# A change to a kernel

A Trainium2 kernel in raw Bass. Each change is traced through the code before it is run; then its result is given, and at the end why.

## The inputs

From the reference program:

~~~python
D_MODEL = 1024
BATCH = 1
SEQ = 1024
DEPTH = 1
PLE_DIM = 256
MLA_HEADS = 8
QK_NOPE = 64
QK_ROPE = 32
V_HEAD = 64
Q_LORA = 384
KV_LORA = 256
ROPE_THETA = 10000.0
Q_BLOCK = 128
SSM_WIDTH = 512
SSM_GROUP = 16
SSM_GROUPS = SSM_WIDTH // SSM_GROUP
SSM_STATE = 64
DT_MIN = 1e-3
DT_MAX = 1e-1
D_FF = 2816
LN_EPS = 1e-5
RMS_EPS = 1e-6
ALPHA = (2.0 * DEPTH) ** 0.25
BETA = (8.0 * DEPTH) ** -0.25
MLA_WIDTH = MLA_HEADS * V_HEAD
SPLIT_POINTS = (Q_LORA,
                Q_LORA + KV_LORA,
                Q_LORA + KV_LORA + QK_ROPE,
                Q_LORA + KV_LORA + QK_ROPE + SSM_WIDTH,
                Q_LORA + KV_LORA + QK_ROPE + SSM_WIDTH + D_MODEL)
IN_COLS = Q_LORA + KV_LORA + QK_ROPE + SSM_WIDTH + 2 * D_MODEL
_first_inputs = first_inputs
_narrow_inputs = first_inputs
CTX_LEN = 256
GRID_W = 64
N_MIXERS = 4
BRANCH_W = D_MODEL // 2
MIX_W = N_MIXERS * BRANCH_W
HEAD_DIM = 64
N_HEADS_A = BRANCH_W // HEAD_DIM
A_CONV = 4
RG_C = 8.0
B_CONV = 3
def setup_inputs(seed=0):
    out = dict(first_inputs(seed))
    for name, value in second_inputs(seed + 1).items():
        if name != "x":
            out[name + "_2"] = value
    return out
def setup_inputs(seed=0):
    import zlib
    import numpy as np
    out = dict(_drawn_inputs(seed))
    spreads = {}
    factors = {'ctx_2': 64.0,
     'c_ctx_2': 64.0,
     'mod_b_2': 8.0,
     'norm_g_2': 8.0,
     'a_wr_2': 64.0,
     'a_br_2': 64.0,
     'a_wi_2': 52.696,
     'a_bi_2': 64.0,
     'a_lam_2': 40.088,
     'b_conv_2': 3.737,
     'c_conv_2': 25.252,
     'c_ln_g_2': 200.0,
     'c_ln_b_2': 200.0,
     'c_pw_2': 7.765,
     'c_pw_b_2': 200.0,
     'd_w_2': 4.682,
     'd_b_2': 200.0,
     'd_scale_2': 31.169,
     'a_conv_2': 8.0}
    for name, (base, spread) in spreads.items():
        noise = np.random.default_rng([zlib.crc32(name.encode()), seed]).standard_normal(out[name].shape)
        drawn = base * np.exp(spread * noise) if base else spread * noise
        out[name] = __import__('jax').numpy.asarray(drawn.astype(out[name].dtype))
    for name, factor in factors.items():
        out[name] = (out[name] * factor).astype(out[name].dtype)
    return out
~~~

## The kernel

This version passes the check below. Parts that the changes do not touch are left out, as marked.

~~~python
import itertools
import numpy as np
import concourse.bass as bass
from concourse import mybir
from concourse.alu_op_type import AluOpType as ALU
F32 = mybir.dt.float32
F32R = mybir.dt.float32r
I32 = mybir.dt.int32
ACT = mybir.ActivationFunctionType
AX = mybir.AxisListType
ALPHA = 2.0 ** 0.25
LN_EPS = 1e-5
# ... lines 13 to 23 left out
class Signal:
    def __init__(self, sem, step):
        self.sem, self.step, self.n, self.at, self.strict = sem, step, 0, {}, False
    def inc(self, *event):
        self.n += self.step
        self.at[event] = self.n
        return self.sem, self.step
    def same(self, *event):
        self.at[event] = self.n
# ... lines 33 to 37 left out
    def wait_ge(self, *events):
        for sem, value in events:
            if value > self.seen.get(sem.name, 0):
                self.seen[sem.name] = value
                self.do.wait_ge(sem, value)
class Silent:
    def wait_ge(self, *a, **k):
        return self
# ... lines 46 to 50 left out
        self.n, self.at, self.ends, self.slot, self.before = n, 0, {}, {}, {}
# ... lines 52 to 56 left out
    def take(self, use, *ends):
        i = self.at % self.n
        self.at += 1
        self.slot[use], self.before[use] = i, self.ends.get(i, ())
        self.ends[i] = ends
        return i
# ... lines 63 to 68 left out
    def take(self):
        self.taken += 1
        return self.taken - 1
# ... lines 72 to 88 left out
def half(h):
    return slice(512 * h, 512 * h + 512)
# ... lines 91 to 95 left out
def build(nc, t, plan):
# ... lines 97 to 102 left out
    mm = signal("matmul_done", 1)
    ac = signal("activation_done", 1)
    ve = signal("vector_done", 1)
# ... lines 106 to 108 left out
    def dma(name):
        return signal("dma_" + name, 16)
# ... lines 111 to 123 left out
    XS = at("XS", 88, [128, 2, 8, 1024], F32R)
    XSf = at("XSf", 88, [128, 2, 8, 1024], F32)
# ... lines 126 to 194 left out
    RW = at("RW", 168, [128, 6, 1024], F32)
# ... lines 196 to 204 left out
    EPS = {LN_EPS: COLB[:, 312:313], RMS_EPS: COLB[:, 313:314]}
# ... lines 206 to 210 left out
    DX2, DC = scratch("DX2", (128, 8, 1024)), scratch("DC", (16, 128, 1024))
# ... lines 212 to 215 left out
    def blk(u, c, w=128):
        return WS[:, u % NSPLIT, 0, c:c + w], WS[:, u % NSPLIT, 1, c:c + w]
    def raw(u, c=0, w=1024):
        return RAW[:, u % NRAW, c:c + w]
    def loaded(u):
        return dma(f"unit{u % NRAW}")(u)
    def bank(*use):
        return PS[:, banks.slot.get(use, 0), :]
    def tmp(*use):
# ... lines 225 to 230 stand in the diff
        if name == "ln4":
            return SQ[k][:]
        return XSf[:, 0, k, half(h)]
    def var_bank(name, h):
        return bank(name, "var", h) if name in LNS else bank("sq", name, h)
    def out_part(p):
        return slice(0, 512) if p == 0 else slice(256 + 256 * p, 512 + 256 * p)
    def held_part(p):
        return HELD[:, 0, :] if p == 0 else HELD[:, 1, 256 * p - 256:256 * p]
# ... lines 240 to 265 left out
    def cat_use(row, h):
        name = ("za", "zb", "cp", "zd")[row // 4]
        return name, row % 4, h
    def cat_in(row, h):
        return stored(*cat_use(row, h))
    def tensor(e):
# ... lines 272 to 285 left out
        def release(u):
            w.left.add(u)
            mm.same("unit", u)
        def product8(u, h, use, tag, pair=xs_pair, beside=False, within=False):
# ... lines 290 to 292 left out
            for k in range(8):
                if within and k == 4:
                    hook()
                e.wait_ge(ac("xs", tag, k, h), ve("xs", tag, k, h))
# ... lines 297 to 413 left out
        def latents():
            us = {i: w.take() for i in (1, 2, 0, 3, 4, 5)}
            for n, (i, h) in enumerate(LATENTS):
# ... lines 417 to 421 left out
                for k in range(8):
                    if k == 4 and n in (0, 2):
                        hook()
                    e.wait_ge(ac("xs", "ln1", k, h), ve("xs", "ln1", k, h))
# ... lines 426 to 435 left out
        def u_rows():
            us = [w.take() for _ in range(4)]
            for p in range(2):
                rows = range(4 * p, 4 * p + 4)
                for s in rows:
                    banks.take(("ub", s), (ac, "uk", s))
                for j, u in enumerate(us):
                    e.wait_ge(w_hi(u), w_lo(u))
                    for k in (2 * j, 2 * j + 1):
                        for h in range(2):
                            e.wait_ge(ac("xs", "ln1", k, h), ve("xs", "ln1", k, h))
                    for s in rows:
# ... lines 448 to 450 left out
                        for q in range(2):
                            x = XS[:, :, 2 * j + q, :].rearrange("p a (n s) -> p a s n", s=8)
# ... lines 453 to 458 left out
        def taps(c):
            def pair(rows, d_, gp, q0, q1):
                tables = CA[(c + 1) % 2]
                return [(BB[rows, r, 16 * d_ + gp, :], tables[rows, d_, r, gp - 4 * c, q0:q1, :].rearrange("p q c -> p (q c)"))
                        for r in range(2)]
            for j2 in range(2):
# ... lines 465 to 469 left out
                for par, use in enumerate(uses):
                    rows, ps, items = slice(64 * par, 64 * par + 64), bank(*use)[0:16], []
                    for j in range(2):
                        gp, o = 4 * c + 2 * j2 + j, 256 * j
                        items += group(ps[:, o + 112:o + 240], pair(rows, 0, gp, 0, 8), last=False)
                        items += group(ps[:, o + 112:o + 128], pair(rows, 1, gp, 8, 9), first=False)
                        items += group(ps[:, o:o + 112], pair(rows, 1, gp, 1, 8))
# ... lines 477 to 531 left out
        def state_outputs():
            for g8 in range(4):
# ... lines 534 to 538 left out
                for par, use in enumerate(uses):
                    rows, items = slice(64 * par, 64 * par + 64), []
                    for j in range(4):
                        gp, pairs = 4 * g8 + j, []
                        for r in range(2):
                            pairs.append((S[rows, gp, r, :], CZ[g8][0][rows, r, j, :]))
                            pairs.append((S[rows, 16 + gp, r, :], CZ[g8][1][rows, r, j, :]))
# ... lines 546 to 611 left out
        def attention():
# ... lines 613 to 638 left out
            def heads_v(b, i):
# ... lines 640 to 646 left out
                for j in range(2):
                    rows = slice(256 * i + 128 * j, 256 * i + 128 * j + 128)
                    pairs = [((CKV[:, 0, k, rows], CKV[:, 1, k, rows]), blk(uv, 512 * k + 256 * b, 256)) for k in range(2)]
# ... lines 650 to 708 left out
            mm.same("att_end")
# ... lines 710 to 748 left out
        def embed():
# ... lines 750 to 752 left out
            for n, (m, h) in enumerate(EMBED):
                us = first if n < 12 else again
                up_ = us["ab"[m // 4]]
# ... lines 756 to 785 left out
        def first_planes():
# ... lines 787 to 789 left out
            for h in range(2):
                for i, (u, (name, sig, end)) in enumerate(zip(us, names)):
# ... lines 792 to 794 left out
                    for k in range(8):
                        if k == 4 and h == 0 and i < 2:
                            next(steps)
                        e.wait_ge(ac("xs", "h", k, h), ve("xs", "h", k, h))
# ... lines 799 to 804 left out
        def mixer():
# ... lines 806 to 825 left out
            for m in range(4):
                plane(m, ("zc", ac, "zc"))
        def c_norm():
# ... lines 829 to 831 left out
                e.wait_ge(ve("ones"), ve("cvs", 3, h), *banks.free(use))
                mms([(bank(*use), ones[:], HELD[:, h, :], True, True)]).then_inc(*mm.inc(*use))
            def squared(h):
                use = ("sq", "c", h)
                banks.take(use, (ac, "rs", "c", h))
                e.wait_ge(ve("cq", h, 3), *banks.free(use))
                mms([(bank(*use), ones[:], tmp("sq", "c", h, 0), True, True)]).then_inc(*mm.inc("sq", "c", h, 3))
            for h in range(2):
                mean(h)
            yield
# ... lines 842 to 848 stand in the diff
                for m in ms:
                    u = w.take()
                    for h in range(2):
                        use = ("ab", m, h)
                        banks.take(use, (ve, *use))
                        product8(u, h, use, "ab", beside=True)
                    release(u)
            side = c_norm()
            ab_pass((0, 5, 6, 7))
            for j in range(2):
# ... lines 859 to 883 left out
            for m in range(8):
                use = ("co", m, 0)
                banks.take(use, (ve, *use))
                product(us[m // 2], 512 * (m % 2), 4, XS[:, 0], XS[:, 1], 0, use, ac("cr", 3), ve("cr", 3))
# ... lines 888 to 905 left out
            for p in (1, 2):
                for m in range(4):
# ... lines 908 to 910 left out
                    mms(group3(bank(*use)[:, 0:256], [(blk(u, 512 * (m % 2) + 128 * k), (XS[:, 0, k, out_part(p)], XS[:, 1, k, out_part(p)]))
# ... lines 912 to 946 left out
    def scalar(e):
        d, w, side = e.do, Units(plan), iter(())
        def act(out, x, f, bias=0.0, scale=1.0):
            return d.activation(out, x, f, bias=bias, scale=scale)
# ... lines 951 to 960 left out
        def halves():
            while (n := w.next_half()) is not None:
# ... lines 963 to 965 left out
                act(WS[:, n % NSPLIT, 0, :], raw(n), ACT.Copy).then_inc(*w_hi.inc(n))
        def release(*us):
            w.left.update(us)
            halves()
# ... lines 970 to 978 left out
        def root(name, h, n, eps, var, end=None, width=512):
            use = ("rs", name, h)
            tmps.take(use, (ve, *(end or use)))
            e.wait_ge(var, ve("eps"), *tmps.free(use))
            act(tmp(*use)[:, 0:width], var_bank(name, h)[:, 0:width], ACT.Sqrt, bias=EPS[eps], scale=1.0 / n).then_inc(*ac.inc(*use))
        def norm(name, h, dead, to_xs=True):
# ... lines 985 to 992 left out
            root(name, h, 1024, LN_EPS, mm(name, "var", 7, h))
            yield
            for k in range(8 if to_xs else 0):
# ... lines 996 to 998 left out
                act(XS[:, 0, k, half(h)], X[:, k, half(h)], ACT.Identity, bias=col(name + "_b", k)).then_inc(
                    *ac.inc("xs", name, k, h))
# ... lines 1001 to 1003 left out
        def ffn(name, with_mod):
            nonlocal side
            mods = 0
            def up(fis):
                us = {fi: (w.take(), w.take()) for fi in fis}
                for h in range(2):
                    for fi in fis:
# ... lines 1011 to 1018 left out
                        act(HS[:, fi % NHS, 0, half(h)], tmp(*use2), ACT.Copy).then_inc(*ac.inc(name, "hs", fi, h))
                        if h:
                            release(*us[fi])
            def mod_unit(n):
                m, q = divmod(n, 4)
                w.left.add(w.take())
                if q == 3:
# ... lines 1026 to 1028 left out
                    act(HELD[0:4, m % 2, :], PS[0:4, 7, :], ACT.Copy).then_inc(*ac.inc("mod", m))
# ... lines 1030 to 1056 left out
            if not with_mod:
                for h in range(2):
                    for k in range(2):
                        e.wait_ge(dma("pe")("pe"))
                        act(pes(k, h)[0], HSf[:, 2 * k + h, 1, 0:512], ACT.Copy).then_inc(*ac.inc("pes", k, h))
        def latents():
            us = {i: w.take() for i in (1, 2, 0, 3, 4, 5)}
            def copy(n):
                i, h = LATENTS[n]
                e.wait_ge(mm("lat", i, h), mm("ln1", "dn", 4, 7, 1))
                act(LAT[:, i, half(h)], bank("lat", i, h), ACT.Copy).then_inc(*ac.inc("lat", i, h))
                if h:
                    release(us[i])
            def biased(h):
                for k in range(8):
                    x = X[:, k, half(h)]
                    e.wait_ge(ve("xs", "ln1", k, h), ac("xs", "ln1", k, h))
# ... lines 1074 to 1096 left out
            for h in range(2):
                root("kv", h, 256, RMS_EPS, mm("sq", "kv", h, 1), ("lat", "kv", 1, h))
# ... lines 1099 to 1103 left out
            root("q", 0, 384, RMS_EPS, mm("sq", "q", 0, 2), ("lat", "q", 2, 0))
# ... lines 1105 to 1107 left out
            root("q", 1, 384, RMS_EPS, mm("sq", "q", 1, 2), ("lat", "q", 2, 1))
        def u_rows():
            us = [w.take() for _ in range(4)]
            for s in range(8):
                e.wait_ge(mm("ub", 3, s), dma("lat")("q"))
                act(UK[:, :, s, :], bank("ub", s).rearrange("p (g c) -> p g c", c=16), ACT.Copy).then_inc(*ac.inc("uk", s))
            release(*us)
        def taps(c):
            for j2 in range(2):
                for par in range(2):
                    e.wait_ge(mm("tp", c, j2), dma(f"kmd{c % 2}")("st", c - 2, 7) if c > 1 else dma("spill_x")("x"))
                    act(TP[c % 2][:, 4 * j2 + par:4 * j2 + par + 3:2, :],
                        bank("tp", c, j2, par)[0:16].rearrange("p (g k) -> p g k", g=2)[:, :, 0:240],
                        ACT.Copy).then_inc(*ac.inc("tp", c, j2, par))
        def u_turn(g4):
            e.wait_ge(mm("ubt", g4), mm("tp", 3, 1), dma("ca1")("st", 3, 1))
            act(UB[:, 4 * g4:4 * g4 + 4, :], bank("ubt", g4).rearrange("p (g k) -> p g k", k=128), ACT.Copy).then_inc(
                *ac.inc("ubt", g4))
        def bt_turn(c):
            for i in range(2):
                e.wait_ge(mm("bt", c, i), mm("s", c - 2, 1) if c > 1 else mm("ubt", 7))
                act(BW[c % 2][:, 2 * i:2 * i + 2], bank("bt", c, i).rearrange("p (g r k) -> p g r k", r=2, k=128),
                    ACT.Copy).then_inc(*ac.inc("bt", c, i))
        def states(c):
            d_ = c // 4
            for i in range(2):
# ... lines 1134 to 1136 left out
                act(S[:, dg:dg + 2, :, 1 - d_:128 - d_], v[:, :, :, d_:127 + d_], ACT.Copy).then_inc(*ac.inc("s", c, i))
        def state_inputs():
# ... lines 1139 to 1154 left out
            for g8 in range(4):
                for par in range(2):
                    e.wait_ge(mm("zk", g8, 1))
                    act(z_part(g8, par), bank("zk", g8, par).rearrange("p (g s c) -> p g s c", s=8, c=16), ACT.Copy).then_inc(
# ... lines 1159 to 1166 left out
        def z_turns():
            for m in range(4):
                e.wait_ge(mm("zt", m, 0), mm("zs", 3))
                act(ZT[:, m, :].rearrange("p (k s) -> p s k", s=8)[:, 0:4, :],
                    bank("zt", m, 0).rearrange("p (s k) -> p s k", k=128), ACT.Copy).then_inc(*ac.inc("zt", m, 0))
                e.wait_ge(ac("zt", m, 0), ve("zt", m, 1))
                act(ZTH[:, m, :], ZT[:, m, :], ACT.Copy).then_inc(*ac.inc("zts", m))
# ... lines 1174 to 1197 left out
        def glu():
            root("cx", 0, 1024, RMS_EPS, mm("sq", "cx", 0, 7), width=256)
            for j in range(2):
                u = w.take()
                for m in (2 * j, 2 * j + 1):
                    for h in range(2):
# ... lines 1204 to 1208 left out
                        act(ZG[:, 0, m, half(h)], tmp(*use), ACT.Copy).then_inc(*ac.inc("zg", m, h))
# ... lines 1210 to 1220 left out
        def context():
            for ct in range(4):
                u = w.take()
                e.wait_ge(mm("vk", ct))
                act(VK[:, ct, 3:259], bank("vk", ct)[:, 0:256], ACT.Copy).then_inc(*ac.inc("vk", ct))
# ... lines 1226 to 1242 left out
            def split(name, dst, i0, n):
                for k in range(n):
# ... lines 1245 to 1247 left out
                    act(dst[:, 0, k, :], LR[i0 + k][:], ACT.Copy).then_inc(*ac.inc("c" + name, k))
# ... lines 1249 to 1255 left out
        def attention():
# ... lines 1257 to 1259 left out
            def q_out(hd, h):
# ... lines 1261 to 1266 left out
                act(x[0:64], PS[0:64, 6 + misc.slot.get(("hq", hd, h), 0), :], ACT.Copy).then_inc(*ac.inc("qa", hd, h))
# ... lines 1268 to 1270 left out
                act(QH[:, hd % 2, 0, half(h)], x, ACT.Copy).then_inc(*ac.inc("qh", hd, h))
                if h and hd in (2, 5, 7):
                    release(uq[(2, 5, 7).index(hd)])
            def k_out(hd, h):
# ... lines 1275 to 1277 left out
                if hd % 2:
                    e.wait_ge(ac("kf", p, h))
                    act(dst, KF[:, half(h)], ACT.Copy).then_inc(*ac.inc("kh", hd, h))
# ... lines 1281 to 1283 left out
                act(dst, ps[0:64], ACT.Copy).then_inc(*ac.inc("kh", hd, h))
                e.wait_ge(ve("kh", hd - 1, h) if hd else mm("yb", 7, 1))
                act(KF[:, half(h)], ps[64:128], ACT.Copy).then_inc(*ac.inc("kf", p, h))
                if h and hd == 6:
                    release(uk)
            def v_out(b, i):
                e.wait_ge(mm("hv", b, i), mm("val", 15) if b else mm("yb", 7, 1))
                act(VH[:, 2 * i:2 * i + 2, :, 0, :], values_bank(b, i).rearrange(
                    "p (n h d) -> p n h d", n=2, h=4), ACT.Copy).then_inc(*ac.inc("vh", b, i))
                if b and i == 3:
                    release(uv)
            def o_out(j):
# ... lines 1296 to 1299 left out
                act(OT[64 * (hd % 2):64 * (hd % 2) + 64, (hd // 2) % 2, 256 * qb:256 * qb + 256],
                    PS[0:64, 6 + misc.slot.get(("val", j), 0), 0:256], ACT.Copy).then_inc(*ac.inc("oc", j))
            def o_split(m, hs=(0, 1)):
                for h in hs:
# ... lines 1304 to 1308 left out
                    act(OTS[:, 0, m, half(h)], heads_out(m)[:, half(h)], ACT.Copy).then_inc(*ac.inc("ots", m, h))
            def turn_out(n):
                p, j, o = (n // 2) % 2, n // 2, 128 * (n % 2)
                for g in range(2):
# ... lines 1313 to 1317 left out
                    act(PT[:, p, 0, 4 * g:4 * g + 4, o:o + 128], PS[:, 4 + g, :].rearrange("p (k q) -> p k q", q=128),
                        ACT.Copy).then_inc(*ac.inc("pt", n, g))
# ... lines 1320 to 1333 left out
            for h in range(2):
                for q in range(2):
                    e.wait_ge(ve("kr0", h))
                    act(KH[64:128, q, 0, half(h)], LR[0][64:128, half(h)], ACT.Copy).then_inc(*ac.inc("kr", h, q))
            ac.same("kr")
# ... lines 1339 to 1366 left out
            ac.same("att_end")
            for i in range(NTMP):
                tmps.ends[i] = ((ac, "att_end"), (ve, "att_end"))
        def attention_rows():
            for j in range(4):
                u = w.take()
                for m in (2 * j, 2 * j + 1):
                    for h in range(2):
                        use = ("ya", m, h)
                        tmps.take(use, (ve, "xs", "mh", m, h), (ac, "xs", "mh", m, h))
                        e.wait_ge(ve("y", m, h))
                        act(MH[:, m, half(h)], tmp(*use), ACT.Copy).then_inc(*ac.inc("xs", "mh", m, h))
# ... lines 1379 to 1390 left out
        def h_part(k, h):
            use = ("hp", h, k)
            tmps.take(use, (ve, "xs", "h", k, h))
            e.wait_ge(ve("hy", k, h))
            act(XS[:, 0, k, half(h)], tmp(*use), ACT.Identity, bias=SHIFT[:, k, 0:1]).then_inc(*ac.inc("xs", "h", k, h))
# ... lines 1396 to 1404 left out
        def embed():
# ... lines 1406 to 1409 left out
            def scale_x(h):
                for k in range(8):
                    x, j = X[:, k, half(h)], 8 * LNS.index("ln3") + k
                    e.wait_ge(ac("xs", "ln3", k, h), ve("xs", "ln3", k, h), ve("ab"))
                    act(x, x, ACT.Identity, bias=AB[:, j:j + 1], scale=ALPHA).then_inc(*ac.inc("sx", k, h))
            def gate(n):
# ... lines 1416 to 1422 left out
                if n in (3, 11, 15):
                    w.left.add(us["ab"[m // 4]])
# ... lines 1425 to 1447 left out
            root("h", 0, 1024, RMS_EPS, mm("sq", "h", 0, 7))
# ... lines 1449 to 1483 left out
        def mixer():
            for ct in range(4):
                us = [w.take() for _ in range(3 if ct else 5)]
                def va_copy(h):
                    e.wait_ge(mm("va", ct, h), *va_free(ct))
                    act(VA[:, 3 + 512 * h:515 + 512 * h], bank("va", ct, h), ACT.Copy).then_inc(*ac.inc("va", ct, h))
                def first_taps():
                    for n in range(2):
                        e.wait_ge(ac("va", ct, 1), *([ve("y2", ct - 1)] if ct else spilled() + [ve("pad", "va")]))
                        act(XC[n][:], VA[:, 3 * n:3 * n + 1024], ACT.Copy, scale=col("a_conv", 16 * n + ct)).then_inc(
                            *ac.inc("xc0", n, ct))
                def dv_copy(h):
                    e.wait_ge(mm("dv", ct, h), *dv_free(ct))
                    act(DV[:, half(h)], bank("dv", ct, h), ACT.Copy).then_inc(*ac.inc("dv", ct, h))
# ... lines 1498 to 1502 left out
                def bc_copy(h):
# ... lines 1504 to 1506 left out
                    act(tmp(*use), bank(*use), ACT.Copy).then_inc(*ac.inc(*use))
# ... lines 1508 to 1525 left out
                else:
# ... lines 1527 to 1531 left out
                    root("h", 1, 1024, RMS_EPS, mm("sq", "h", 1, 7))
# ... lines 1533 to 1551 left out
                for h in range(2):
                    tmps.take(("bh", ct, h), (ve, "zbm", ct, h))
                release(w.take())
                gate_rows("zb", ct)
                gate_rows("za", ct)
                for h in range(2):
                    tmps.take(("dh", ct, h), (ve, "zdm", ct, h))
                gate_rows("zd", ct)
            for m in range(4):
                u = w.take()
# ... lines 1562 to 1568 stand in the diff
                    use = ("sq", "c", h, k)
                    tmps.take(use, (ve, "cq", h, k) if k else (mm, "sq", "c", h, 3))
# ... lines 1571 to 1602 stand in the diff
                    hook()
                    hook()
                    release(u)
            side = c_norm()
            ab_pass((0, 5, 6, 7))
            for j in range(2):
                u = w.take()
                for m in (2 * j, 2 * j + 1):
                    for h in range(2):
                        to_cat(("cp", m, h))
                release(u)
            ab_pass((1, 2))
            for k in range(4):
                e.wait_ge(dma("sg")("sg"), mm("cp", 3, 1))
                act(AC[:, 0, k, :], ACf[:, 1, k, :], ACT.Copy).then_inc(*ac.inc("ac", k))
# ... lines 1618 to 1620 left out
            for k in range(4):
                e.wait_ge(dma("rows2")("rows"))
                act(XS[:, 0, k, :], XSf[:, 1, k, :], ACT.Copy).then_inc(*ac.inc("cr", k))
# ... lines 1624 to 1637 left out
            for m in range(4, 8):
                square(m, 1, ve, "sqs", max(m, 5) - 4, 1, cols=half(1))
                if m == 4:
                    root("out", 0, 1024, RMS_EPS, mm("sq", "out", 0, 7))
# ... lines 1642 to 1644 left out
            for p in (1, 2):
                for m in range(4):
                    square(m, p, *((ve, "sqs", 4 + m, p) if m < 3 else (mm, "sq", "out", p, 7)))
                    if p == 2 and m == 1:
                        root("out", 1, 1024, RMS_EPS, mm("sq", "out", 1, 7), width=256)
            root("out", 2, 1024, RMS_EPS, mm("sq", "out", 2, 7), width=256)
        for h in range(2):
            for k in range(8):
# ... lines 1653 to 1656 left out
                act(XS[:, 0, k, half(h)], X[:, k, half(h)], ACT.Copy).then_inc(*ac.inc("xs", "x", k, h))
# ... lines 1658 to 1662 left out
        act(CHI, cvec, ACT.Copy).then_inc(*ac.inc("cvs"))
# ... lines 1664 to 1676 left out
    def vector(e):
# ... lines 1678 to 1703 left out
        def release(*us):
            w.left.update(us)
            halves()
        def low(out, x, x_hi):
            return tt(out, x, x_hi.bitcast(F32), ALU.subtract)
# ... lines 1709 to 1719 left out
        def norm(name, h, src, ready, to_xs=True):
# ... lines 1721 to 1737 left out
            def part(k):
                e.wait_ge(ac("xs", name, k, h))
                stt(XS[:, 1, k, half(h)], X[:, k, half(h)], col(name + "_b", k), XS[:, 0, k, half(h)].bitcast(F32),
                    ALU.add, ALU.subtract).then_inc(*ve.inc("xs", name, k, h))
            for k in range(8):
                x = X[:, k, half(h)]
                e.wait_ge(ve("rs", name, h), ac(name, "sq", 7, h))
                scaled = stt(x, x, col(name + "_g", k), s, ALU.mult, ALU.mult)
                if to_xs:
                    scaled.then_inc(*ve.inc(name, "y", k, h))
# ... lines 1748 to 1751 left out
                else:
                    scaled.then_inc(*ve.inc(name, "y0", k, h))
# ... lines 1754 to 1756 left out
        def scale_x(name, hs=(0, 1)):
            j = 8 * LNS.index(name)
            for h in hs:
                for k in range(8):
                    x = X[:, k, half(h)]
                    e.wait_ge(ve(*x_at[k, h]), ve("xs", name, k, h), ve("ab"))
                    ts(x, x, ALPHA, AB[:, j + k:j + k + 1], ALU.mult, ALU.add).then_inc(*ve.inc("sx", name, k, h))
                    x_at[k, h] = ("sx", name, k, h)
        def scale_first():
            for h in range(2):
                for k in range(8):
                    x = X[:, k, half(h)]
                    e.wait_ge(ve("xs", "x", k, h))
# ... lines 1770 to 1778 left out
        def ffn(name, with_mod, scale, held):
# ... lines 1780 to 1783 left out
            def up(fis):
                us = {fi: (w.take(), w.take()) for fi in fis}
                for h in range(2):
                    for fi in fis:
# ... lines 1788 to 1793 left out
                        low(HS[:, fi % NHS, 1, half(h)], tmp(*use2), HS[:, fi % NHS, 0, half(h)]).then_inc(*ve.inc(name, "hs", fi, h))
# ... lines 1795 to 1845 left out
        def latents():
# ... lines 1847 to 1875 left out
            ve.same("ssm_end")
# ... lines 1877 to 1889 left out
        def output_powers(c):
# ... lines 1891 to 1898 left out
            ve.same("ca", c)
        def input_powers(c2):
# ... lines 1901 to 1907 left out
            ve.same("bt", c2)
# ... lines 1909 to 1941 left out
        def ssm_steps():
# ... lines 1943 to 2001 left out
            e.wait_ge(ve("ln1", "y", 7, 1), ve("xs", "ln1", 7, 1))
# ... lines 2003 to 2158 left out
        def state_outputs(us):
# ... lines 2160 to 2165 left out
            for m in range(4):
# ... lines 2167 to 2170 left out
                low(ZTL[:, m, :], ZT[:, m, :], ZTH[:, m, :]).then_inc(*ve.inc("zts", m))
            release(us[15])
        def rope_k(h):
            rope = LR[0]
            e.wait_ge(dma("cs0")("cs"), dma("lr0")("lr"), ve("cxy", 7))
# ... lines 2176 to 2182 left out
        def glu():
# ... lines 2184 to 2187 left out
            for j in range(2):
                u = w.take()
                for m in (2 * j, 2 * j + 1):
                    for h in range(2):
# ... lines 2192 to 2195 left out
                        low(ZG[:, 1, m, half(h)], x, ZG[:, 0, m, half(h)]).then_inc(*ve.inc("zg", m, h))
# ... lines 2197 to 2206 left out
        def context():
# ... lines 2208 to 2210 left out
            for ct in range(4):
                u = w.take()
                for n in range(2):
# ... lines 2214 to 2220 left out
                    ve.same("kx", n, ct)
# ... lines 2222 to 2234 left out
            def split(name, dst, i0, n):
                for k in range(n):
                    e.wait_ge(ac("c" + name, k), *([ve("cq", 0)] if name == "q" and k == 2 else ()))
                    low(dst[:, 1, k, :], LR[i0 + k][:], dst[:, 0, k, :]).then_inc(*ve.inc("c" + name, k))
# ... lines 2239 to 2251 left out
            ve.same("hst")
            ssm_rows(3)
            split("q", CQ, 3, 3)
        def attention():
# ... lines 2256 to 2258 left out
            def q_out(hd, h):
                x = HELD[:, h, :]
                e.wait_ge(mm("hq", hd, h), dma("cs")("cs"))
# ... lines 2262 to 2268 left out
                low(QH[:, hd % 2, 1, half(h)], x, QH[:, hd % 2, 0, half(h)]).then_inc(*ve.inc("qh", hd, h))
                if h and hd in (2, 5, 7):
                    release(uq[(2, 5, 7).index(hd)])
            def k_out(hd, h):
                src = KF[:, half(h)] if hd % 2 else PS[0:64, 6 + misc.slot.get(("hk", hd // 2, h), 0), :]
                e.wait_ge(ac("kh", hd, h))
                low(KH[0:64, hd % 2, 1, half(h)], src, KH[0:64, hd % 2, 0, half(h)]).then_inc(*ve.inc("kh", hd, h))
                if h and hd == 6:
                    release(uk)
            def v_out(b, i):
                e.wait_ge(ac("vh", b, i))
                low(VH[:, 2 * i:2 * i + 2, :, 1, :], values_bank(b, i).rearrange(
# ... lines 2281 to 2305 left out
            def turn_out(n):
                p, o = (n // 2) % 2, 128 * (n % 2)
                for g in range(2):
                    e.wait_ge(ac("pt", n, g))
                    low(PT[:, p, 1, 4 * g:4 * g + 4, o:o + 128], PS[:, 4 + g, :].rearrange("p (k q) -> p k q", q=128),
                        PT[:, p, 0, 4 * g:4 * g + 4, o:o + 128]).then_inc(*ve.inc("pt", n, g))
            def o_split(m, hs=(0, 1)):
                for h in hs:
                    e.wait_ge(ac("ots", m, h))
                    low(OTS[:, 1, m, half(h)], heads_out(m)[:, half(h)], OTS[:, 0, m, half(h)]).then_inc(*ve.inc("ots", m, h))
            for h in range(2):
                k_out(0, h)
            for h in range(2):
                for q in range(2):
                    e.wait_ge(ac("kr", h, q))
                    low(KH[64:128, q, 1, half(h)], LR[0][64:128, half(h)], KH[64:128, q, 0, half(h)]).then_inc(*ve.inc("kr", h, q))
            ve.same("kr")
# ... lines 2323 to 2351 left out
            ve.same("att_end")
        def attention_rows():
            for j in range(4):
                u = w.take()
                for m in (2 * j, 2 * j + 1):
                    for h in range(2):
# ... lines 2358 to 2362 left out
                        e.wait_ge(ac("xs", "mh", m, h))
                        low(ML[:, m, half(h)], x, MH[:, m, half(h)]).then_inc(*ve.inc("xs", "mh", m, h))
# ... lines 2365 to 2390 left out
        def h_rows(h):
            def part(k):
                e.wait_ge(ac("xs", "h", k, h))
                stt(XS[:, 1, k, half(h)], tmp("hp", h, k), SHIFT[:, k, 0:1], XS[:, 0, k, half(h)].bitcast(F32),
                    ALU.add, ALU.subtract).then_inc(*ve.inc("xs", "h", k, h))
# ... lines 2396 to 2406 left out
        def embed():
# ... lines 2408 to 2410 left out
            def low_rows(h):
                for k in range(2):
                    hi, lo = pes(k, h)
                    e.wait_ge(ac("pes", k, h))
                    low(lo, HSf[:, 2 * k + h, 1, 0:512], hi).then_inc(*ve.inc("pes", k, h))
            def x_now(k, h):
                return ve("pe", k, h)
            def add(n):
# ... lines 2419 to 2427 left out
                if n in (3, 11, 15):
                    w.left.add(us["ab"[m // 4]])
# ... lines 2430 to 2474 left out
        def pool_rows(ct):
            own, hw_, cw = DV[:].rearrange("p (r c) -> p r c", c=64), 1 << ct, 64 + (2 << ct)
            def rows(q, a, b):
                return D[(q - 1) % 2][:].rearrange("p (r c) -> p r c", c=64)[:, 8 + a:8 + b, :]
            for q in range(ct):
                s, lo_ = 1 << q, 1 - (2 << q)
                if q:
                    e.wait_ge(ve("pr", ct, q - 1), *[po("pad", ct, j) for j in range(min(ct, 2))])
                    tt(rows(q + 1, lo_, 16 - s), rows(q, lo_, 16 - s), rows(q, lo_ + s, 16), ALU.add).then_inc(*ve.inc("prm", ct, q))
                    d.tensor_copy(rows(q + 1, 16 - s, 16), rows(q, 16 - s, 16)).then_inc(*ve.inc("pr", ct, q))
                else:
                    e.wait_ge(ac("dv", ct, 1), ve("pl", ct - 1))
                    tt(rows(1, 0, 15), own[:, 0:15, :], own[:, 1:16, :], ALU.add).then_inc(*ve.inc("prm", ct, 0))
                    d.tensor_copy(rows(1, -1, 0), own[:, 0:1, :]).then_inc(*ve.inc("pra", ct, 0))
                    d.tensor_copy(rows(1, 15, 16), own[:, 15:16, :]).then_inc(*ve.inc("pr", ct, 0))
# ... lines 2490 to 2494 left out
            if ct:
                tt(mid, rows(ct, -hw_, 16 - hw_), rows(ct, 0, 16), ALU.add).then_inc(*ve.inc("pc", ct, -1))
# ... lines 2497 to 2529 left out
        def mixer():
            for ct in range(4):
# ... lines 2532 to 2538 left out
                for n in range(2):
# ... lines 2540 to 2544 left out
                    ve.same("xc", n, ct)
# ... lines 2546 to 2552 left out
                def convolve(n):
                    for j in itertools.islice(taps, n):
# ... lines 2555 to 2561 left out
                        if j == 30:
                            ve.same("cv", ct)
                def b_taps():
                    for h in range(2):
# ... lines 2566 to 2572 left out
                        ve.same("bh", ct, h)
# ... lines 2574 to 2601 left out
                for h in range(2):
                    e.wait_ge(mm("dw", ct, h), *tmps.free(("dh", ct, h)))
                    ts(tmp("dh", ct, h), bank("dw", ct, h), col("d_b", ct), col("d_scale", ct), ALU.add, ALU.mult).then_inc(
                        *ve.inc("dw", ct, h))
                convolve(6)
                gate_rows("zd", ct, lambda h: ve("dw", ct, h), lambda h: tmp("dh", ct, h))
                convolve(31)
                if ct:
                    for h in range(2):
                        s = HELD[:, h, :]
# ... lines 2612 to 2618 stand in the diff
                ts(HELD[:, h, :], bank("cm", h), 1.0 / 512, None, ALU.mult).then_inc(*ve.inc("cm", h))
            def center(h):
                for k in range(4):
                    x = CV[:, k, half(h)]
                    e.wait_ge(ve("cm", h))
                    tt(x, x, HELD[:, h, :], ALU.subtract).then_inc(*ve.inc("cc", h, k))
            def sum_squares(h):
                s = tmp("sq", "c", h, 0)
                for k in range(1, 4):
                    e.wait_ge(ac("sq", "c", h, 0), ac("sq", "c", h, k), *([ve("cq", h, k - 1)] if k > 1 else ()))
                    tt(s, s, tmp("sq", "c", h, k), ALU.add).then_inc(*ve.inc("cq", h, k))
# ... lines 2630 to 2634 left out
                    e.wait_ge(ve("rs", "c", h), ac("sq", "c", h, 3))
                    stt(x, x, col("c_ln_g", k), HELD[:, h, :], ALU.mult, ALU.mult).then_inc(*ve.inc("cy", h, k))
            def split(h):
                for k in range(4):
                    e.wait_ge(ac("csh", h, k))
                    low(CVL[:, k, half(h)], CV[:, k, half(h)], CVH[:, k, half(h)]).then_inc(*ve.inc("csl", h, k))
            for h in range(2):
                mean(h)
            yield
# ... lines 2644 to 2652 stand in the diff
                split(h)
                yield
# ... lines 2655 to 2665 stand in the diff
                e.wait_ge(mm(*use), ve(*x_in[m, h]) if (m, h) in x_in else dma(f"x2{m}")("x"))
                stt(x, bank(*use), GATE[:, m, 0:1], x, ALU.mult, ALU.add).then_inc(*ve.inc(*use))
                x_in[m, h] = use
            def ab_pass(ms):
                for m in ms:
                    u = w.take()
                    for h in range(2):
                        hook()
                        gated_add(("ab", m, h))
# ... lines 2675 to 2677 left out
            for j in range(2):
                u = w.take()
                for m in (2 * j, 2 * j + 1):
                    for h in range(2):
                        e.wait_ge(mm("cp", m, h), ac("zc", 3, 1), *tmps.free(("cp", m, h)))
# ... lines 2683 to 2686 left out
            for k in range(4):
                e.wait_ge(ac("ac", k))
                low(AC[:, 1, k, :], ACf[:, 1, k, :], AC[:, 0, k, :]).then_inc(*ve.inc("ac", k))
# ... lines 2690 to 2696 left out
            for k in range(4):
                e.wait_ge(ac("cr", k))
                low(XS[:, 1, k, :], XSf[:, 1, k, :], XS[:, 0, k, :]).then_inc(*ve.inc("cr", k))
# ... lines 2700 to 2742 left out
            ve.same("sqs", 3, 2)
# ... lines 2744 to 2758 left out
        d.memset(EPS[LN_EPS], LN_EPS).then_inc(*ve.inc("eps0"))
        d.memset(EPS[RMS_EPS], RMS_EPS).then_inc(*ve.inc("eps"))
        for h in range(2):
            for k in range(8):
# ... lines 2763 to 2765 left out
                e.wait_ge(ac("xs", "x", k, h), dma(f"x{h}{k // 2}")("x"))
                low(XS[:, 1, k, half(h)], X[:, k, half(h)], XS[:, 0, k, half(h)]).then_inc(*ve.inc("xs", "x", k, h))
# ... lines 2768 to 2770 left out
        low(CLO, cvec, CHI).then_inc(*ve.inc("cvs"))
        e.wait_ge(dma("const")("cols"))
        ts(AB, col("ln1_b", 0, 32), ALPHA, None, ALU.mult).then_inc(*ve.inc("ab"))
# ... lines 2774 to 2794 left out
    def sync(e):
# ... lines 2796 to 2807 left out
        def store_cat(row, h, done):
            use = cat_use(row, h)
            e.wait_ge(done)
            d.dma_start(DC[row, :, half(h)], tmp(*use)).then_inc(*dma(f"cat{tmps.slot.get(use, 0)}").inc("cat", *use))
# ... lines 2812 to 2903 left out
        d.dma_start(CS0[64:128, :], t["rope"]).then_inc(*dma("cs0").inc("cs"))
# ... lines 2905 to 2922 left out
        d.dma_start(CS[64:128, :], t["rope"]).then_inc(*dma("cs").inc("cs"))
# ... lines 2924 to 2954 left out
        for ct in range(4):
# ... lines 2956 to 2958 left out
            if ct == 0:
                for q in range(4):
                    e.wait_ge(ac("ln4", "y", 2 * q + 1, 1))
                    d.dma_start(DX2[:, 2 * q:2 * q + 2, :], X[:, 2 * q:2 * q + 2, :]).then_inc(*dma(f"spill4{q}").inc("x2"))
            for row, name, n in ((4 + ct, "zbm", 7), (ct, "zam", 8), (12 + ct, "zdm", 9)):
                loads(232 + 10 * ct + n)
                for h in range(2):
                    store_cat(row, h, ve(name, ct, h))
            loads(242 + 10 * ct)
# ... lines 2968 to 2975 stand in the diff
        loads(277)
        for m in range(4):
            for h in range(2):
                store_cat(8 + m, h, ve("cp", m, h))
            if m % 2:
                loads(278 + m // 2)
        loads(282)
# ... lines 2983 to 2989 stand in the diff
        d.dma_start(XSf[:, 1, 0:4, :], DC[8:12].rearrange("k p n -> p k n")).then_inc(*dma("rows2").inc("rows"))
        loads(290)
        for p in range(3):
            for k in (1, 3, 5, 7):
                e.wait_ge(ve("fin", k, p))
                d.dma_start(t["out"].rearrange("k p n -> p k n")[:, k - 1:k + 1, out_part(p)], X[:, k - 1:k + 1, out_part(p)]).then_inc(
                    *dma(f"out{p}{k}").inc("out"))
        e.wait_ge(*[dma(f"out{p}{k}")("out") for p in range(3) for k in (1, 3, 5, 7)])
    engines = (tensor, vector, scalar, gpsimd, sync)
# ... lines 2999 to 3054 left out
def pack(i):
# ... lines 3056 to 3094 left out
    va, za, bb, bc, bv, zb, ca, cg, zc, dv, zd = slot
    for ct in range(4):
        w += [(v[ct], "split") for v in (va, dv, cg, ca, bc, bv, bb, zb, za, zd)]
    w += [(u, "split") for u in zc]
    cpw = by_m(i["c_pw_2"][0])
    wo = i["w_out_2"][0]
    ab, d4, c4 = by_m(wo[:1024]), by_m(wo[1536:]), by_m(wo[1024:1536])
    w += [(ab[m], "split") for m in (0, 5, 6, 7)]
    w += [(np.concatenate([cpw[2 * j], cpw[2 * j + 1]], axis=1), "split") for j in range(2)]
    w += [(ab[m], "split") for m in (1, 2, 3, 4)]
# ... lines 3105 to 3176 left out
~~~

## The check

Each version is built for the chip and then run in the instruction-level simulator with its race detector on. The run must end, and the outputs must be finite and agree with the reference within bounds. A version can fail by a data race, a semaphore race, a deadlock, NaN or inf, wrong values, a read of memory that it has not written, or a refusal by the build. The simulator fills memory that was never written with NaN and refuses most reads of bytes that still belong to an earlier tile.

## Change 1, to the kernel above

~~~diff
--- before.py
+++ after.py
@@ -225,6 +225,8 @@
         return TMP[:, tmps.slot.get(use, 0), :]
     def xs_pair(k, h):
         return XS[:, 0, k, half(h)], XS[:, 1, k, half(h)]
+    def ab_row(k, h):
+        return RW[:, k, half(h)] if k < 6 else XSf[:, 1, k, half(h)]
     def mh_pair(k, h):
         return MH[:, k, half(h)], ML[:, k, half(h)]
     def squares(name, k, h):
@@ -842,7 +844,6 @@
             for h in range(2):
                 yield
                 squared(h)
-                yield
         def outputs():
             nonlocal side
             def ab_pass(ms):
@@ -1562,7 +1563,13 @@
                 for h in range(2):
                     e.wait_ge(mm("zc", m, h), ve("y2", 3), ve("y3", 3), ve("zam", 3, 1))
                     act(ZC[:, m, half(h)], bank("zc", m, h), ACT.Silu).then_inc(*ac.inc("zc", m, h))
+                    if m == 3:
+                        cat_rows(h)
                 release(u)
+        def cat_rows(h):
+            for k in range(8):
+                e.wait_ge(dma("rw")("rw"), mm("zc", 3, h), *([dma(f"rows{h}")("rows")] if k > 5 else ()))
+                act(XS[:, 0, k, half(h)], ab_row(k, h), ACT.Copy).then_inc(*ac.inc("xs", "ab", k, h))
         def c_norm():
             def squared(h):
                 for k in range(4):
@@ -1571,32 +1578,25 @@
                     e.wait_ge(ve("cc", h, k), *tmps.free(use))
                     act(tmp(*use), CV[:, k, half(h)], ACT.Square).then_inc(*ac.inc(*use))
             def scaled(h):
-                root("c", h, 512, LN_EPS, mm("sq", "c", h, 3))
                 for k in range(4):
                     x = CV[:, k, half(h)]
                     e.wait_ge(ve("cy", h, k))
                     act(x, x, ACT.Silu, bias=col("c_ln_b", k)).then_inc(*ac.inc("cs", h, k))
                 for k in range(4):
-                    e.wait_ge(ac("cs", h, k), ve("xs", "ab", 5, 0))
+                    e.wait_ge(ac("cs", h, k), ve("xs", "ab", 5, 1))
                     act(CVH[:, k, half(h)], CV[:, k, half(h)], ACT.Copy).then_inc(*ac.inc("csh", h, k))
             squared(0)
-            for _ in range(3):
-                yield
+            yield
+            yield
             squared(1)
-            scaled(0)
-            for _ in range(2):
-                yield
-            scaled(1)
-            yield
+            for h in range(2):
+                root("c", h, 512, LN_EPS, mm("sq", "c", h, 3))
+                yield
+            for h in range(2):
+                scaled(h)
+                yield
         def outputs():
             nonlocal side
-            for k in range(8):
-                if k < 6:
-                    e.wait_ge(dma("rw")("rw"), mm("zc", 3, 1))
-                else:
-                    e.wait_ge(dma("rows0")("rows"))
-                act(XS[:, 0, k, :], RW[:, k, :] if k < 6 else XSf[:, 1, k, :], ACT.Copy).then_inc(*ac.inc("xs", "ab", k, 0))
-                ac.same("xs", "ab", k, 1)
             def ab_pass(ms):
                 for m in ms:
                     u = w.take()
@@ -2612,7 +2612,14 @@
                         e.wait_ge(ve("cv", ct), ve("cvs", ct - 1, h) if ct > 1 else ve("ln4", "y0", 7, h))
                         tt(s, s if ct > 1 else CV[:, 0, half(h)], CV[:, ct, half(h)], ALU.add).then_inc(*ve.inc("cvs", ct, h))
             for m in range(4):
-                release(w.take())
+                u = w.take()
+                if m < 3:
+                    release(u)
+            for h in range(2):
+                for k in range(8):
+                    e.wait_ge(ac("xs", "ab", k, h))
+                    low(XS[:, 1, k, half(h)], ab_row(k, h), XS[:, 0, k, half(h)]).then_inc(*ve.inc("xs", "ab", k, h))
+            release(u)
         def c_norm():
             def mean(h):
                 e.wait_ge(mm("cm", h))
@@ -2644,9 +2651,10 @@
             for h in range(2):
                 center(h)
             yield
+            sum_squares(0)
+            yield
+            sum_squares(1)
             for h in range(2):
-                sum_squares(h)
-                yield
                 scale(h)
                 yield
             for h in range(2):
@@ -2655,11 +2663,6 @@
         def outputs():
             nonlocal side
             x_in = {}
-            for k in range(8):
-                x = RW[:, k, :] if k < 6 else XSf[:, 1, k, :]
-                e.wait_ge(ac("xs", "ab", k, 0))
-                low(XS[:, 1, k, :], x, XS[:, 0, k, :]).then_inc(*ve.inc("xs", "ab", k, 0))
-                ve.same("xs", "ab", k, 1)
             def gated_add(use):
                 _, m, h = use
                 x = X[:, m, half(h)]
@@ -2968,8 +2971,10 @@
         e.wait_ge(*[cat_in(row, h) for row in range(6) for h in range(2)], ve("bh", 3, 1), mm("dw", 3, 1), ve("pl", 3))
         d.dma_start(RW[:], DC[0:6].rearrange("k p n -> p k n")).then_inc(*dma("rw").inc("rw"))
         loads(275)
-        e.wait_ge(*[cat_in(row, h) for row in (6, 7) for h in range(2)], mm("zc", 3, 1))
-        d.dma_start(XSf[:, 1, 6:8, :], DC[6:8].rearrange("k p n -> p k n")).then_inc(*dma("rows0").inc("rows"))
+        for h in range(2):
+            e.wait_ge(cat_in(6, h), cat_in(7, h), mm("zc", 3, h))
+            d.dma_start(XSf[:, 1, 6:8, half(h)], DC[6:8].rearrange("k p n -> p k n")[:, :, half(h)]).then_inc(
+                *dma(f"rows{h}").inc("rows"))
         e.wait_ge(ve("cv", 3), ve("xc", 1, 3), ve("zam", 3, 1), *spilled())
         for k in (0, 5, 6, 7):
             x_back(k)
@@ -2983,7 +2988,7 @@
         e.wait_ge(ve("cp", 3, 1))
         for k in (1, 2, 3, 4):
             x_back(k)
-        e.wait_ge(*[cat_in(12 + k, h) for k in range(4) for h in range(2)], ac("xs", "ab", 5, 0), ve("xs", "ab", 5, 0))
+        e.wait_ge(*[cat_in(12 + k, h) for k in range(4) for h in range(2)], ac("xs", "ab", 5, 1), ve("xs", "ab", 5, 1))
         d.dma_start(ACf[:, 1], DC[12:16].rearrange("k p n -> p k n")).then_inc(*dma("sg").inc("sg"))
         loads(286)
         e.wait_ge(*[cat_in(8 + k, h) for k in range(4) for h in range(2)], mm("ab", 4, 1))
~~~

### Trace

**Step 1. The diff, hunk by hunk.**
- New helper `ab_row(k, h)`: a half of `RW` for k < 6, a half of `XSf[:, 1, k]` for k = 6, 7.
- Tensor `c_norm`: the trailing `yield` after `squared(h)` goes.
- Scalar `mixer`: for m == 3, `cat_rows(h)` runs after each ZC activation and before `release(u)`. It writes `XS[:, 0, k, half(h)]` and increments `("xs","ab",k,h)`.
- Scalar `c_norm`: `root` leaves `scaled`, the yields move, and the CVH copy waits on `("xs","ab",5,1)`. The full-width copies leave `outputs`.
- Vector `mixer`: the last zc unit is released only after 16 half-width `low` calls.
- Vector `c_norm`: both `sum_squares` precede both `scale`. The `low` loop leaves `outputs`.
- Sync: the rows 6, 7 load splits into `rows0` and `rows1`. The `sg` load waits on (5, 1).

**Step 2. Does the split load overwrite planes still being read?** `e.wait_ge(cat_in(6, h), cat_in(7, h), mm("zc", 3, h))` guards `XSf[:, 1, 6:8, half(h)]`. `product8` takes its operand by `xs_pair(k, h)`, so the zc product for h = 0 reads columns 0..511 only. The Trainium skill (TensorE: Matmul & The Clock Gate) states that MATMULs start and complete in program order, so `mm("zc",3,0)` covers every earlier reader of half 0. The h = 1 product reads columns 512..1023, disjoint from the first load. The DRAM side reads rows 6 and 7, of which `store_cat` writes `DC[row, :, half(h)]`. Both stores of that half are awaited.

**Step 3. Who writes the bytes before each new read?** Scalar waits on `dma("rw")` for RW and adds `dma(f"rows{h}")` when k > 5. Its write to plane 0 waits on `mm("zc", 3, h)`. Vector waits on `ac("xs", "ab", k, h)` and then overwrites plane 1. For k = 6, 7 that is an in-place subtract on identical elements, after scalar's read. For k < 6 the plane 1 write inherits scalar's mm wait. The operands are in SBUF as before, now in halves. `dma("rows1")` is a new name in the printed lines; whether an unseen line uses it is not printed.

**Step 4. Removed events.** The old code used `ac.same("xs","ab",k,1)` and `ve.same(...)`. Now each of the 16 (k, h) pairs has its own increment on each engine, and `product8` awaits exactly (k, h). With h outermost, (5, 1) is the 14th increment, so it covers all twelve RW halves. `sg` waits on both engines' (5, 1). CVH waits on vector's (5, 1), and scalar's own RW reads precede that increment, which vector awaited. (5, 0) does not by itself cover half 1, but all the printed waits moved.

**Step 5. Can `cat_rows(0)` block the queue for ever?** Scalar stands before ZC(3, 1) and before releasing the last zc unit.
- `rw` waits for stores of rows 0..5, `bh`, `dw` and `pl` of ct = 3, all before the zc units.
- `rows0` needs `mm("zc",3,0)`. Tensor needs no result of `cat_rows` for it.
- Sync issues `loads(275)` first. If that needed the last zc unit's release, a cycle would close.

By the plan, zc takes four units, then four ab units, then two cpw units. `loads(277)` precedes the cp stores, so a literal numbering is off or `loads` reaches some units past it; its body and NRAW and NSPLIT are left out. A load needs the RAW slot's conversion, which needs the release of the unit NSPLIT before it. `u_rows` sweeps four units twice before release, so NSPLIT is at least 4. With the literal numbering of zc as 272..275, reach 275 + 3 = 278 and even one RAW slot, the needed conversion is 277, needing release of 273, done at m = 1. The numbering is inferred, and so is the margin.

**Step 6. Vector's late release.** Vector releases m = 0..2, then lows half 0 and half 1, then releases. Half 1 needs `rows1`, which needs `mm("zc",3,1)`, independent of vector's release since that unit is already converted. Tensor's first ab unit was converted at an earlier release with NSPLIT at least 4. `cat_rows` is defined after `mixer` textually, but both are closures of `scalar`, whose body runs afterwards.

**Step 7. The side steps, by hook.** Vector calls `hook()` before each `gated_add`, and scalar calls two per unit. Tensor's hook placement under `beside` is left out; one per product is taken.
- Hook 1: tensor mean(0, 1); vector mean; scalar squared(0).
- Hook 2: vector center; tensor and scalar empty.
- Hook 3: vector sum_squares(0); tensor squared(0); scalar squared(1), root(0).
- Hook 4: vector sum_squares(1), scale(0); tensor squared(1); scalar root(1).
- Hook 5: vector scale(1); scalar scaled(0).
- Hook 6: vector split(0); scalar scaled(1).
- Hook 7: vector split(1).

Does tensor's earlier squared(1), in product 4, wait on something behind product 4? It needs `cq 1 3`, emitted before scale(0) and after gated_add 3, which needs product 3. Closed. Vector scale(0) needs root(0), which needs tensor squared(0) in product 3. Scale(1) at hook 5 needs root(1), which needs tensor hook 4. Scaled(0) needs `cy 0`, emitted at vector hook 4. No arc points backwards.

**Step 8. Slots.** Scalar's tmp takes stay in the order sq 0 ×4, sq 1 ×4, rs 0, rs 1, so slots are unchanged. With only four tmps, squared(1) would wait on `mm sq c 0 3` (tensor hook 3), and root(0) on `mm sq c 1 3` (tensor hook 4). Both are met without root(0). In the bank ring, sq 1 now comes before ab(6, 0); reuse goes through `banks.free`, and its end `("rs","c",1)` follows from that same matmul. An ab bank two or more uses back is freed by gated_add 3 or earlier.

**Step 9. HELD in `scale(0)`.** It overwrites `HELD[:, 0, :]`, which center(0) read. `ac rs` follows `mm sq`, `cq`, `ac sq`, then `ve cc 0 k`, so all four reads are complete. The x rewrite waits on `ac("sq","c",h,3)`. Values are unchanged: the same arithmetic in halves.

**Step 10. Weighing.** No printed line opens a race. The riskiest new access is the `rows0` DMA into plane 1 while zc(3, 1) still runs, closed by `mm("zc", 3, h)` with the half slice. The remaining risk is a cycle through the unseen `loads` body or hook placement. The forecast is that the version passes.

Verdict before the run: it passes the check (chance of passing: 83 in 100).

### Result

The version passed the check. It also gave the right result on a Trainium2 chip.

## Why change 1 passed

A near version failed with a semaphore race:

~~~text
SemaphoreRace: SP (I-1073) increments semaphore 188:dma_rows0 from 16 to 32 and is not ordered after Activation (I-20419)'s wait for it >= 16, which can be met by SP (I-1070) (incremented it to 16) and also by this update: on hardware the wait may pass after either.
~~~

From that version to this one:

~~~diff
--- before.py
+++ after.py
@@ -1569,5 +1569,5 @@
         def cat_rows(h):
             for k in range(8):
-                e.wait_ge(dma("rw")("rw"), mm("zc", 3, h), *([dma("rows0")("rows", h)] if k > 5 else ()))
+                e.wait_ge(dma("rw")("rw"), mm("zc", 3, h), *([dma(f"rows{h}")("rows")] if k > 5 else ()))
                 act(XS[:, 0, k, half(h)], ab_row(k, h), ACT.Copy).then_inc(*ac.inc("xs", "ab", k, h))
         def c_norm():
@@ -2975,5 +2975,5 @@
             e.wait_ge(cat_in(6, h), cat_in(7, h), mm("zc", 3, h))
             d.dma_start(XSf[:, 1, 6:8, half(h)], DC[6:8].rearrange("k p n -> p k n")[:, :, half(h)]).then_inc(
-                *dma("rows0").inc("rows", h))
+                *dma(f"rows{h}").inc("rows"))
         e.wait_ge(ve("cv", 3), ve("xc", 1, 3), ve("zam", 3, 1), *spilled())
         for k in (0, 5, 6, 7):
~~~

The easiest place to break was the split load of cat rows 6 and 7. The one DMA became two on SP, and Activation now reads half 0 while half 1 may be in flight. The second is held only by `e.wait_ge(cat_in(6, h), cat_in(7, h), mm("zc", 3, h))`; nothing there waits for the first DMA or for Activation.

`*dma(f"rows{h}").inc("rows")` and the matching wait `dma(f"rows{h}")("rows")` give each half its own semaphore, so only its own DMA can meet each wait.

The near version counted both halves on `dma_rows0`. Its message names I-1070 (to 16), I-1073 (16 to 32) and Activation's wait I-20419 for >= 16, and says that I-1073 is not ordered after that wait. The lines that differ are exactly that increment and that wait.

The message states the race; the later increment would also have been safe if it were ordered after the first DMA's increment, and nothing orders it so. The Trainium skill (DMA: Bandwidth & Descriptors) adds the harm: two DMAs in flight on one semaphore can fill the count before the first has fully landed.

The bytes are safe too: the first DMA writes only columns 0 to 511 of plane 1, whose last matmul readers `mm("zc", 3, 0)` covers, since MATMULs complete in program order.

The trace in hindsight. The outcome was right, but part of the cause was missed. Steps 2 and 3 decided it, closing the data side with `mm("zc", 3, h)` and the half slice. No step asked whether the two DMAs could meet each other's wait; step 3 treats "rows1" only as a new name, and step 10 speaks only of a race on memory.

Step 5 rested on a guessed reach of `loads` and an inferred unit numbering, and step 7 on tensor's hook placement, which is left out. The pass shows that no deadlock arose in the run; it does not confirm those numbers. It also settles step 3's doubt about an unseen use of `rows1`, as far as the checker sees.

To carry over. When one DMA is split into two so that a consumer can start on the first part, check that each in-flight part has its own semaphore, or that the later increment is ordered after the earlier one or after the wait for it.
